# A change to a kernel

A Trainium2 kernel in Tile for eight cores. Each change is traced through the code before it is run; then its result is given, and at the end why.

## The inputs

From the reference program:

~~~python
D_MODEL = 2048
BATCH = 1
SEQ = 256
DEPTH = 1
CHUNK = 64
M_WIDTH = D_MODEL // 2
R_WIDTH = D_MODEL - M_WIDTH
M_HEADS = 4
M_HEAD_DIM = M_WIDTH // M_HEADS
R_BLOCKS = 8
R_BLOCK_DIM = R_WIDTH // R_BLOCKS
CONV_WIDTH = 4
LRU_C = 8.0
N_GROUPS = 4
EXPERTS_PER_GROUP = 8
N_EXPERTS = N_GROUPS * EXPERTS_PER_GROUP
TOP_K = 2
D_EXPERT = D_MODEL // 4
MOE_BLOCK = 128
EPS = 1e-6
IN_SPLITS = [M_WIDTH, M_WIDTH, M_WIDTH, M_WIDTH, M_HEADS, M_HEADS, R_WIDTH, R_WIDTH]
IN_WIDTH = sum(IN_SPLITS)
kernel_name = 'hybrid_mlstm_rglru_hmoe_block'
_first_inputs = setup_float32
_narrow_inputs = setup_float32
~~~

The reference program's inputs, by name, type and shape, before any split over the cores:

~~~text
x: bfloat16 [1, 256, 2048]
c: bfloat16 [1, 2048]
w_ada: bfloat16 [1, 2048, 12288]
b_ada: bfloat16 [1, 12288]
w_in: bfloat16 [1, 2048, 6152]
b_gates: bfloat16 [1, 8]
conv_qk: bfloat16 [1, 4, 2048]
mh_norm_g: bfloat16 [1, 1024]
lru_conv_w: bfloat16 [1, 4, 1024]
lru_conv_b: bfloat16 [1, 1024]
w_lru_a: bfloat16 [1, 8, 128, 128]
b_lru_a: bfloat16 [1, 1024]
w_lru_x: bfloat16 [1, 8, 128, 128]
b_lru_x: bfloat16 [1, 1024]
lru_lambda: bfloat16 [1, 1024]
lru_norm_g: bfloat16 [1, 1024]
w_out: bfloat16 [1, 2048, 2048]
w_group: bfloat16 [1, 2048, 4]
b_group: bfloat16 [1, 4]
w_router: bfloat16 [1, 2048, 32]
b_router: bfloat16 [1, 32]
w_e_gate: bfloat16 [1, 32, 2048, 512]
w_e_up: bfloat16 [1, 32, 2048, 512]
w_e_down: bfloat16 [1, 32, 512, 2048]
final_g: bfloat16 [2048]
~~~

## The kernel

This version passes the check below. Parts that the changes do not touch are left out, as marked.

~~~python
import numpy as np
from contextlib import ExitStack
from concourse import bass, mybir
BF = mybir.dt.bfloat16
F32 = mybir.dt.float32
I32 = mybir.dt.int32
OP = mybir.AluOpType
AF = mybir.ActivationFunctionType
AX = mybir.AxisListType
A4 = ("core_a", "core_b")
A8 = ("core_a", "core_b", "hbm")
ALL = [list(range(8))]
EPS = 1e-6
LN64 = 4.1588830833596715
def input_shard_spec():
    return {
        "mh_norm_g": (None, A4),
        "lru_conv_w": (None, None, A4),
        "lru_conv_b": (None, A4),
        "b_lru_a": (None, A4),
        "b_lru_x": (None, A4),
        "lru_lambda": (None, A4),
# ... lines 23 to 30 left out
def kernel(tc, ins, outs):
    nc = tc.nc
    V, S, G, T, Y = nc.vector, nc.scalar, nc.gpsimd, nc.tensor, nc.sync
    NU = 5
    NF = 12
    tab = np.zeros((8, 192), np.float32)
    for r in range(8):
# ... lines 38 to 45 left out
        tab[r, 180:185] = [1, -12.5, 12.5, 1, 1]
    sel_tab = nc.inline_tensor(tab)
    with tc.sbuf_pool(name="cst", bufs=1) as cst, tc.sbuf_pool(name="wring", bufs=11) as wring, \
            tc.sbuf_pool(name="big", bufs=3) as big, tc.sbuf_pool(name="sm", bufs=2) as sm, \
            tc.psum_pool(name="pa", bufs=4) as pa, tc.psum_pool(name="pb", bufs=4) as pb:
        def bank(pool=pb):
            return pool.tile([128, 512], F32, name="bank")
        def wtile():
            return wring.tile([128, 4096], BF, name="w")
        def bigt(dt=BF):
            return big.tile([128, 4096], BF, name="bigt")
        cT = cst.tile([128, 16], BF, name="cT")
        Y.dma_start(out=cT[:], in_=ins["c"][0].rearrange("(p a) -> p a", a=16))
        x_sb = big.tile([128, 2, 2048], BF, name="bigt")
        xv = ins["x"][0].rearrange("(t p) c -> p t c", p=128)
        Y.dma_start(out=x_sb[:, 0], in_=xv[:, 0])
        Y.dma_start(out=x_sb[:, 1], in_=xv[:, 1])
        pid = nc.partition_id()
        h4 = pid // 2
        par = pid % 2
        ag1 = cst.tile([128, 8, 4], F32, name="ag1")
        agh = cst.tile([128, 8, 42], F32, name="agh")
        yall = cst.tile([128, 8, 2, 256], BF, name="yall")
        x1all = cst.tile([128, 8, 2, 256], BF, name="x1all")
        lgall = cst.tile([128, 8, 2, 37], F32, name="lgall")
        rs = yall
        fin = x1all
        fss = cst.tile([128, 8, 2], F32, name="fss")
        stream = []
        def dep(inst, other, sync=False):
            tc.add_manual_dep(inst.ins, other.ins.name, mybir.DependencyInfo(mybir.DependencyClass.Sync if sync else mybir.DependencyClass.NoSync, mybir.DependencyReason.DATA), reason="order")
        def bulk1(out, in_, free=False, **kw):
            if free:
                Y.dma_start(out=out, in_=in_, **kw)
                return
            d = Y.dma_start(out=out, in_=in_, **kw)
            if len(stream) >= 4:
                dep(d, stream[-4], True)
            stream.append(d)
        def bulk(out, in_, split, n=4, **kw):
            for q in range(n):
                if split == 1 and out.shape[1] == 2 and n == 4:
                    o, i = out[:, q // 2, (q % 2) * 1024:(q % 2 + 1) * 1024], in_[:, q // 2, (q % 2) * 1024:(q % 2 + 1) * 1024]
                else:
                    w = out.shape[1] // n
                    o, i = out[:, q * w:(q + 1) * w], in_[:, q * w:(q + 1) * w]
                bulk1(o, i, **kw)
        def table(name, after):
            p = S.preload_act_table_set(name)
            if after is not None:
                dep(p, after)
            return p
        brow2 = cst.tile([2, 256], BF, name="brow2")
        prow = cst.tile([14, 256], BF, name="prow")
        cq = ins["conv_qk"][0].rearrange("j (g c) -> j g c", g=2)
        Y.dma_start(out=prow[0:4, :], in_=cq[:, 0, bass.ds(h4 * 256, 256)])
        idf = cst.tile([128, 128], F32, name="idf")
        G.memset(idf[:], 0.0)
        G.affine_select(out=idf[:], in_=idf[:], compare_op=OP.not_equal, fill=1.0, base=0, pattern=[[-1, 128]], channel_multiplier=1)
        brow = cst.tile([6, 256], BF, name="brow")
        G.dma_start(out=brow[:], in_=ins["b_ada"][0].rearrange("(s r c) -> s r c", s=6, r=8)[:, bass.ds(pid, 1), :].rearrange("s r c -> s (r c)"))
        G.dma_start(out=brow2[:], in_=ins["b_ada"][0].rearrange("(s h r c) -> s h r c", s=6, h=4, r=2)[5, bass.ds(h4, 1)].rearrange("h r c -> (h r) c"))
        G.dma_start(out=prow[4:8, :], in_=cq[:, 1, bass.ds(h4 * 256, 256)])
        for i, n in enumerate(["mh_norm_g", "lru_conv_b", "b_lru_a", "b_lru_x", "lru_lambda", "lru_norm_g"]):
            G.dma_start(out=prow[8 + i:9 + i, :], in_=ins[n][:])
        G.dma_start(out=prow[0:4, :], in_=ins["lru_conv_w"][0], cond=par > 0)
        wav = ins["w_ada"][0].rearrange("(p a) (s r c) -> p a s r c", p=128, s=6, r=8)
        wada = {}
        def load_ada(s):
            t = wtile()
            v = t[:].rearrange("p (a c) -> p a c", c=256)
            bulk(v, wav[:, :, s, bass.ds(pid, 1), :].rearrange("p a r c -> p a (r c)"), 8)
            wada[s] = v
        load_ada(1)
        load_ada(0)
        wr = cst.tile([128, 2, 36], BF, name="wr")
        bg = cst.tile([1, 8], BF, name="bg")
        brt = cst.tile([1, 36], BF, name="brt")
        fgr = cst.tile([1, 256], BF, name="fgr")
        G.dma_start(out=fgr[:], in_=ins["final_g"][:].unsqueeze(0))
        wlr = cst.tile([128, 2, 2, 128], BF, name="wlr")
        oh = cst.tile([128, 192], F32, name="oh")
        xsh = cst.tile([128, 2, 256], BF, name="xsh")
        wiv = ins["w_in"][0].rearrange("(a p) c -> p a c", p=128)
        c0 = par * 4104
        def load_in(c, cond=None, n=4):
            t = wtile()
            v = t[:].rearrange("p (a c) -> p a c", c=256)
            kw = dict(n=n) if cond is None else dict(cond=cond, n=n, free=True)
            bulk(v, wiv[:, :, bass.ds(c, 256)], 8, **kw)
            return v
        evn = par < 1
        wA = load_in(h4 * 256 + c0)
        wB = load_in(h4 * 256 + c0 + 1024)
        wg = cst.tile([128, 16, 8], BF, name="wg")
        Y.dma_start(out=wg[:], in_=wiv[:, :, 4096:4104])
        G.dma_start(out=oh[:], in_=sel_tab[bass.ds(pid, 1), :].rearrange("o c -> (o c)").partition_broadcast(128))
        G.dma_start(out=bg[:], in_=ins["b_gates"][:])
        Y.dma_start(out=wlr[:, 0], in_=ins["w_lru_a"][0].rearrange("n c d -> c n d"), cond=par > 0)
        Y.dma_start(out=wlr[:, 1], in_=ins["w_lru_x"][0].rearrange("n c d -> c n d"), cond=par > 0)
        wC = load_in(h4 * 256 + 2048, evn, 1)
        wD = load_in(h4 * 256 + 3072, evn, 1)
        G.dma_start(out=wr[:, :, 0:4], in_=ins["w_group"][0].rearrange("(i p) c -> p i c", p=128))
        G.dma_start(out=wr[:, :, 4:36], in_=ins["w_router"][0].rearrange("(i p) c -> p i c", p=128))
        G.dma_start(out=brt[:, 0:4], in_=ins["b_group"][:])
        G.dma_start(out=brt[:, 4:36], in_=ins["b_router"][:])
        load_ada(3)
        for q, w in enumerate((wC, wD)):
            bulk(w, wav[:, :, 5, bass.ds(h4 * 2 + q, 1), :].rearrange("p a r c -> p a (r c)"), 8, n=1, free=True, cond=par > 0)
        load_ada(4)
        load_ada(2)
        wo_t = wtile()
        wo = wo_t[:].rearrange("p (a c) -> p a c", c=256)
        bulk(wo, ins["w_out"][0].rearrange("(a p) c -> p a c", p=128), 8)
        def load_whole(e, cond=None):
            kw = {} if cond is None else dict(cond=cond)
            tl = []
            for k, n_ in enumerate(("w_e_gate", "w_e_up", "w_e_down")):
                src = ins[n_][0][bass.ds(e, 1)].rearrange("r a b -> (r a) b").rearrange("(a p) f -> p a f", p=128)
                n = 8 if k < 2 else 2
                for q in range(2):
                    t = wtile()
                    v = t[:].rearrange("p (a f) -> p a f", a=n)
                    bulk(v, src[:, q * n:(q + 1) * n, :], n // 2, **kw)
                    tl.append(v)
            return tl
        def load_half(e, cond=None, pieces=4):
            kw = dict(n=pieces) if cond is None else dict(cond=cond, n=pieces)
            tl = []
            for k, n_ in enumerate(("w_e_gate", "w_e_up", "w_e_down")):
                src = ins[n_][0][bass.ds(e, 1)].rearrange("r a b -> (r a) b")
                t = wtile()
                if k < 2:
                    v = t[:].rearrange("p (a f) -> p a f", f=256)
                    bulk(v, src.rearrange("(a p) f -> p a f", p=128)[:, :, bass.ds(par * 256, 256)], 8, **kw)
                else:
                    v = t[:].rearrange("p (a f) -> p a f", f=2048)
                    bulk(v, src.rearrange("(h a p) f -> p h a f", p=128, a=2)[:, bass.ds(par, 1)].rearrange("p h a f -> p (h a) f"), 1, **kw)
                tl.append(v)
            return tl
        wex0 = load_whole(pid)
        wex1 = load_half(h4 + 8)
        idb = cst.tile([128, 128], BF, name="idb")
        V.tensor_copy(idb[:], idf[:])
        onef = cst.tile([128, 128], F32, name="onef")
        V.memset(onef[:], 1.0)
        zrow = cst.tile([1, 128], BF, name="zrow")
        V.memset(zrow[:], 0.0)
        oneb = cst.tile([128, 256], BF, name="oneb")
        V.memset(oneb[:], 1.0)
        e6 = cst.tile([6, 6, 2], BF, name="e6")
        V.memset(e6[:], 0.0)
        V.tensor_copy(e6[:, :, 0], idf[0:6, 0:6])
        upf = cst.tile([128, 128], F32, name="upf")
        G.affine_select(out=upf[:], in_=onef[:], compare_op=OP.is_ge, fill=0.0, base=0, pattern=[[1, 128]], channel_multiplier=-1)
        G.tensor_copy(xsh[:], x_sb[:, :, bass.ds(pid * 256, 256)])
        sub = cst.tile([128, 128], BF, name="sub")
        G.affine_select(out=sub[:], in_=oneb[:, 0:128], compare_op=OP.is_gt, fill=0.0, base=0, pattern=[[1, 128]], channel_multiplier=-1)
        neg = cst.tile([128, 128], F32, name="neg")
        V.tensor_scalar(neg[:], upf[:], -1e30, 1e30, OP.mult, OP.add)
        iot = cst.tile([128, 256], BF, name="iot")
        G.iota(iot[:], pattern=[[1, 256]], base=1, channel_multiplier=0, allow_small_or_imprecise_dtypes=True)
        epst = cst.tile([128, 3], F32, name="epst")
# ... lines 209 to 212 left out
        def rsq(out, ssum, scale, tb=None):
            i = S.activation(out, ssum, AF.Ln, bias=eps, scale=scale)
            if tb is not None:
                dep(i, tb)
            return S.activation(out, out, AF.Exp, scale=-0.5)
        with tc.collective(replica_groups=ALL, sems=11, shared_outs=[ag1[:], agh[:], yall[:], x1all[:], lgall[:], fss[:]]) as cc:
            ct = sm.tile([128, 16], F32, name="ct")
# ... lines 220 to 223 left out
            cs = sm.tile([128, 16], F32, name="cs")
            V.tensor_tensor(cs[:], ct[:], cT[:], OP.mult)
            chl = cst.tile([128, 16, 2], BF, name="chl")
            V.tensor_copy(chl[:, :, 0], cs[:])
            V.tensor_tensor(chl[:, :, 1], cs[:], chl[:, :, 0], OP.subtract)
            mod = cst.tile([128, 6, 2], F32, name="mod")
            def adaln(segs, after=None):
                p = bank()
                pv = p[:, 0:24].rearrange("p (s i k) -> p s i k", s=6, i=2)
                for s in segs:
                    for i in range(2):
                        m = T.matmul(pv[:, s, i, :], brow[:, i * 128:(i + 1) * 128], e6[:, s, :], start=True, stop=False)
                        if after is not None:
                            dep(m, after)
                        for a in range(16):
                            after_ = T.matmul(pv[:, s, i, :], wada[s][:, a, i * 128:(i + 1) * 128], chl[:, a, :], start=False, stop=(a == 15))
                lo, hi = min(segs), max(segs) + 1
                V.tensor_reduce(mod[:, lo:hi, :].rearrange("p s i -> p (s i)"), pv[:, lo:hi].rearrange("p s i k -> p (s i) k"), AX.X, OP.add)
                return after_
            ss = cst.tile([128, 3], F32, name="ss")
            rst = cst.tile([128, 2], F32, name="rst")
            sq = big.tile([128, 2, 2048], BF, name="bigt")
# ... lines 246 to 254 left out
            xT = xT_t[:].rearrange("p (a c) -> p a c", c=256)
            lastT = adaln([1])
            for g in range(4):
                pt = bank(pa)
                pv = pt[:].bitcast(BF).rearrange("p (a t c) -> p a t c", a=4, t=2)
                for k in range(4):
                    for t in range(2):
                        i = T.transpose(pv[:, k, t, :], xn[:, t, (4 * g + k) * 128:(4 * g + k + 1) * 128], idb[:])
                        if lastT is not None:
                            dep(i, lastT)
                        lastT = i
                if g % 2 == 0:
                    V.tensor_copy(xT_t[:, g * 1024:(g + 1) * 1024], pt[:].bitcast(BF))
                elif g == 1:
                    S.copy(xT_t[:, g * 1024:(g + 1) * 1024], pt[:].bitcast(BF))
                else:
                    V.tensor_copy(xT_t[:, 3072:3584], pt[:].bitcast(BF)[:, 0:512])
                    S.copy(xT_t[:, 3584:4096], pt[:].bitcast(BF)[:, 512:1024])
                if g == 1:
                    lastT = adaln([0], lastT)
            my1 = cst.tile([128, 4], F32, name="my1")
            V.tensor_scalar(my1[:, 0:2], mod[:, 1, :], 1.0, None, OP.add)
            V.tensor_copy(my1[:, 2:4], mod[:, 0, :])
            inc = cc.remote_dma_broadcast_einops(ag1[:], my1[:], remote_sem=cc.sems[0], repeat="R p f -> S p R f")
            mxs = ExitStack()
            mx = mxs.enter_context(tc.sbuf_pool(name="mx", bufs=1, reuse_waits="tile"))
            pc = cst.tile([128, 2, 14], F32, name="pc")
            ptp = bank()
            for i in range(2):
                lastP = T.transpose(ptp[:].bitcast(BF)[:, i * 14:(i + 1) * 14], prow[:, i * 128:(i + 1) * 128], idb[0:14, 0:14])
                dep(lastP, lastT)
                lastT = lastP
            V.tensor_copy(pc[:].rearrange("p i c -> p (i c)"), ptp[:].bitcast(BF)[:, 0:28])
            warm = bank()
            for _ in range(9):
                i = T.matmul(warm[:, 0:256], idb[:], xT[:, 0], start=True, stop=True)
                dep(i, lastT)
                lastT = i
            dg = mx.tile([128, 2, 2, 4, 128], BF, name="dg")
            for k in range(2):
# ... lines 295 to 297 left out
            rawA = mx.tile([128, 2, 259], BF, name="rawA")
            rawB = mx.tile([128, 2, 259], BF, name="rawB")
# ... lines 300 to 310 left out
            ls = cst.tile([128, 2], F32, name="ls")
            lab = sm.tile([128, 2], F32, name="lab")
            lamf = V.scalar_tensor_tensor(lab[:], pc[:, :, 12], -1.0, pc[:, :, 12], OP.mult, OP.max)
            S.activation(lab[:], lab[:], AF.Exp, scale=-1.0)
            lastlam = S.activation(lab[:], lab[:], AF.Ln, bias=onef[:, 0:1])
            V.scalar_tensor_tensor(ls[:], pc[:, :, 12], 0.0, lab[:], OP.min, OP.subtract)
            V.tensor_scalar(ls[:], ls[:], 4.0, None, OP.mult)
            dep(lamf, lasth)
            def inproj(w, raw, after, mid=None):
                ps = [bank(pa), bank(pa)]
                for a in range(16):
                    for i in range(2):
                        m = T.matmul(ps[i][:, 0:256], w[:, a, i * 128:(i + 1) * 128], hnT[:, a], start=(a == 0), stop=(a == 15))
                        if after is not None:
                            dep(m, after)
                            after = None
                    if a == 9 and mid is not None:
                        after = mid(m)
                V.tensor_copy(raw[:, 0, 3:259], ps[0][:, 0:256])
                S.copy(raw[:, 1, 3:259], ps[1][:, 0:256])
                return m
            def conv(k, raw, p, after=None):
                for i in range(2):
                    for j in range(4):
                        m = T.matmul(p[:, i * 256:(i + 1) * 256], dg[:, k, i, j, :], raw[:, i, j:j + 256], start=(j == 0), stop=(j == 3))
                        if after is not None:
                            dep(m, after)
                            after = None
                return m
            m = inproj(wA, rawA, lastT)
            gp = bank()
            for t in range(2):
                dep(T.matmul(gp[:, t * 8:t * 8 + 8], oneb[0:1, 0:128], bg[0:1, :], start=True, stop=False), m)
                for a in range(16):
                    m = T.matmul(gp[:, t * 8:t * 8 + 8], hnT[:, a, t * 128:(t + 1) * 128], wg[:, a, :], start=False, stop=(a == 15))
            cvA = bank()
            m = conv(0, rawA, cvA, m)
            ysend = cst.tile([128, 2, 256], BF, name="ysend")
            payh = cst.tile([128, 42], F32, name="payh")
            G.memset(payh[:], 0.0)
            gm = mx.tile([128, 2, 2, 4], F32, name="gm")
            V.tensor_tensor(gm[:].rearrange("p t k c -> p (t k) c"), gp[:, 0:16].rearrange("p (t c) -> p t c", c=4),
                            oh[:, 32:36].unsqueeze(1).broadcast_to([128, 4, 4]), OP.mult)
            gif = mx.tile([128, 2, 2], F32, name="gif")
            V.tensor_reduce(gif[:].rearrange("p t k -> p (t k)"), gm[:].rearrange("p t k c -> p (t k) c"), AX.X, OP.add)
            ig, fg = gif[:, :, 0], gif[:, :, 1]
            lf = mx.tile([128, 2], F32, name="lf")
            ab = mx.tile([128, 2], F32, name="ab")
            V.scalar_tensor_tensor(ab[:], fg, -1.0, fg, OP.mult, OP.max)
            S.activation(ab[:], ab[:], AF.Exp, scale=-1.0)
            tb = table("exp_and_others", S.activation(ab[:], ab[:], AF.Ln, bias=onef[:, 0:1]))
            dep(tb, lastlam)
            tbu = tb
            V.scalar_tensor_tensor(lf[:], fg, 0.0, ab[:], OP.min, OP.subtract)
            lfb = mx.tile([128, 2, 128], F32, name="lfb")
            for t in range(2):
                V.tensor_scalar(lfb[:, t], onef[:], lf[:, t:t + 1], None, OP.mult)
            fp = bank()
            def cums(after):
                dep(T.matmul(fp[:, 0:1], upf[:], lf[:, 0:1], start=True, stop=True), after)
                T.matmul(fp[:, 1:2], onef[:], lf[:, 0:1], start=True, stop=False)
                T.matmul(fp[:, 1:2], upf[:], lf[:, 1:2], start=False, stop=True)
                T.matmul(fp[:, 256:384], lfb[:, 0], upf[:], start=True, stop=True)
                T.matmul(fp[:, 384:512], lfb[:, 0], onef[:], start=True, stop=False)
                return T.matmul(fp[:, 384:512], lfb[:, 1], upf[:], start=False, stop=True)
            m = inproj(wB, rawB, m, cums)
            xr = mx.tile([128, 2, 256], F32, name="xr")
            xrb = mx.tile([128, 2, 256], BF, name="xrb")
# ... lines 379 to 381 left out
            ac = mx.tile([128, 2], F32, name="ac")
            V.tensor_tensor(ac[:], ig, fp[:, 0:2], OP.subtract)
            acb = mx.tile([128, 2], F32, name="acb")
            V.tensor_scalar(acb[:], ac[:], -LN64, None, OP.add)
            dgA = mx.tile([128, 2, 128], F32, name="dgA")
            for t in range(2):
                V.tensor_scalar(dgA[:, t], idf[:], ac[:, t:t + 1], None, OP.mult)
            wrf = cst.tile([128, 2, 36], F32, name="wrf")
            G.tensor_copy(wrf[:], wr[:])
            b8 = cst.tile([1, 36], F32, name="b8")
            G.tensor_scalar(b8[:], brt[:], 0.125, None, OP.mult)
            with tc.If(evn) as cnd:
# ... lines 394 to 396 left out
                zer = mx.tile([128, 256], F32, name="zer")
                V.memset(zer[:], 0.0)
                M = mx.tile([128, 256], F32, name="M")
                V.tensor_tensor_scan(M[:], ap[:, 0:256], zer[:], 0.0, OP.max, OP.max)
                X = mx.tile([128, 3, 128], F32, name="X")
# ... lines 402 to 404 left out
                E = mx.tile([128, 3, 128], F32, name="E")
                dep(S.activation(E[:, 0:2], X[:, 0:2], AF.Exp, bias=acb[:, 0:1], scale=-1.0), tb)
                S.activation(E[:, 2], X[:, 2], AF.Exp, bias=acb[:, 1:2], scale=-1.0)
                emb = mx.tile([128, 256], F32, name="emb")
# ... lines 409 to 413 left out
                for k, p in enumerate((cvA, cvB)):
                    th = mx.tile([128, 512], F32, name=f"th{k}")
                    lastk = S.activation(th[:], p[:], AF.Tanh, scale=0.5)
                    dep(lastk, tb)
                    qt = mx.tile([128, 2, 256], BF, name=f"qk{k}")
# ... lines 419 to 421 left out
                va = mx.tile([128, 2, 256], BF, name="va")
# ... lines 423 to 436 left out
                P = mx.tile([128, 3, 128], BF, name="P")
                V.tensor_tensor(P[:].rearrange("p a c -> p (a c)"), sp[:, 0:384], E[:].rearrange("p a c -> p (a c)"), OP.mult)
                og = mx.tile([128, 2, 256], F32, name="og")
                gh = mx.tile([128, 2], F32, name="gh")
                V.tensor_scalar(gh[:], pc[:, :, 8], 0.5, None, OP.mult)
                def oproj(i, lo, hi, p, after):
                    for a in range(lo, hi):
                        m = T.matmul(p[:, 0:256], wD[:, a, i * 128:(i + 1) * 128], hnT[:, a], start=(a == 0), stop=(a == 15))
                        if after is not None:
                            dep(m, after)
                            after = None
                    return m
# ... lines 449 to 454 left out
                den = mx.tile([128, 256], F32, name="den")
                d2 = mx.tile([128, 256], BF, name="d2")
# ... lines 457 to 462 left out
                nsq = mx.tile([128, 2, 256], BF, name="nsq")
# ... lines 464 to 477 left out
                ng = mx.tile([128, 2, 256], F32, name="nog")
# ... lines 479 to 491 left out
            with cnd.Else():
                hb = mx.tile([128, 2, 2], F32, name="hb")
# ... lines 494 to 496 left out
                for k in range(2):
                    p = bank()
                    tt = mx.tile([128, 2, 256], F32, name=f"tg{k}")
                    for i in range(2):
# ... lines 501 to 503 left out
                        prev = ii
                    tg.append(tt)
                p = bank()
                pv = p[:, 0:8].rearrange("p (q i k) -> p q i k", q=2, i=2)
                for q, w in enumerate((wC, wD)):
                    for i in range(2):
                        T.matmul(pv[:, q, i, :], brow2[:, i * 128:(i + 1) * 128], e6[0:2, q, :], start=True, stop=False)
                        for a in range(16):
                            T.matmul(pv[:, q, i, :], w[:, a, i * 128:(i + 1) * 128], chl[:, a, :], start=False, stop=(a == 15))
                V.tensor_reduce(payh[:, 38:42], pv.rearrange("p q i k -> p (q i) k"), AX.X, OP.add)
                la = tg[0]
                aa = mx.tile([128, 2, 256], F32, name="og")
                for i in range(2):
                    V.tensor_scalar(la[:, i], la[:, i], 1.0, ls[:, i:i + 1], OP.add, OP.mult)
                gr = rawB[:, :, 3:259]
                ge = mx.tile([128, 2, 256], F32, name="th0")
                gq = mx.tile([128, 2, 256], F32, name="th1")
                V.scalar_tensor_tensor(gq[:], gr, 0.044715, gr, OP.mult, OP.mult)
                V.scalar_tensor_tensor(gq[:], gq[:], 1.0, gr, OP.add, OP.mult)
                tl_ = mx.tile([128, 2, 256], F32, name="tl")
# ... lines 524 to 540 left out
                ysq = mx.tile([128, 2, 256], BF, name="nsq")
                sp = bank()
                rr = mx.tile([128, 2, 256], F32, name="nog")
                for i in range(2):
# ... lines 545 to 551 left out
                    V.scalar_tensor_tensor(ysend[:, i], yr[:, i], pc[:, i, 13:14], rr[:, i], OP.mult, OP.mult)
            mxs.close()
            lts = ExitStack()
            lt = lts.enter_context(tc.sbuf_pool(name="lt", bufs=2, reuse_waits="tile"))
            inc = cc.remote_dma_broadcast_einops(yall[:], ysend[:], remote_sem=cc.sems[1], repeat="R p i c -> S p R i c")
            lastT = adaln([3])
            shb = lt.tile([128, 2, 128], F32, name="shb2", bufs=1)
            for i in range(2):
                V.tensor_scalar(shb[:, i], onef[:], mod[:, 3, i:i + 1], None, OP.mult)
            V.tensor_copy(payh[:, 0:2], mod[:, 3, :])
            lastT = adaln([4], lastT)
            p = bank()
            dep(T.matmul(p[:, 0:36], onef[0:1, :], b8[:], start=True, stop=False), lastT)
            for i in range(2):
                lastT = T.matmul(p[:, 0:36], shb[:, i], wrf[:, i, :], start=False, stop=(i == 1))
            S.copy(payh[:, 2:38], p[:, 0:36])
            inch = cc.remote_dma_broadcast_einops(agh[:], payh[:], remote_sem=cc.sems[2], repeat="R p f -> S p R f")
            sc2 = cst.tile([128, 2], F32, name="sc2")
            V.tensor_scalar(sc2[:], mod[:, 4, :], 1.0, None, OP.add)
            wsc = cst.tile([128, 2, 36], F32, name="wsc")
            for i in range(2):
                V.tensor_scalar(wsc[:, i], wrf[:, i], sc2[:, i:i + 1], None, OP.mult)
            lastT = adaln([2], lastT)
            xshT = cst.tile([128, 2, 256], F32, name="xshT")
            pxt = bank()
            for i in range(2):
                for t in range(2):
                    m = T.transpose(pxt[:].bitcast(BF)[:, i * 256 + t * 128:i * 256 + (t + 1) * 128], xsh[:, t, i * 128:(i + 1) * 128], idb[:])
                    dep(m, lastT)
                    lastT = m
            V.tensor_copy(xshT[:].rearrange("p i c -> p (i c)"), pxt[:].bitcast(BF)[:, 0:512])
            warm = bank()
            for _ in range(7):
                m = T.matmul(warm[:], idb[:], hnT[:, 0:2].rearrange("p a c -> p (a c)"), start=True, stop=True)
                dep(m, lastT)
                lastT = m
            cc.wait_inc(cc.sems[1], inc, acquire=[yall[:]])
            x1T = cst.tile([128, 2, 256], F32, name="x1T")
            x1b = cst.tile([128, 2, 256], BF, name="x1b")
            sqT = lt.tile([128, 2, 256], F32, name="sqT", bufs=1)
            xsT = lt.tile([128, 2, 256], BF, name="xsT", bufs=1)
            pay = cst.tile([128, 2, 37], F32, name="pay")
            for i in range(2):
                p = bank()
                for k in range(16):
                    r, q = k // 2, k % 2
                    a = r + q if r % 2 == 0 else 8 + (r - 1) + q
                    m = T.matmul(p[:, 0:256], wo[:, a, i * 128:(i + 1) * 128], yall[:, r, q, :], start=(k == 0), stop=(k == 15))
                    if i == 0 and k == 0:
                        dep(m, lastT)
                V.scalar_tensor_tensor(x1T[:, i], p[:, 0:256], mod[:, 2, i:i + 1], xshT[:, i], OP.mult, OP.add)
                lsq = S.activation(sqT[:, i], x1T[:, i], AF.Square)
                V.tensor_scalar(xsT[:, i], x1T[:, i], sc2[:, i:i + 1], None, OP.mult)
            p3 = [bank(pa), bank(pa)]
            for i in range(2):
                for t in range(2):
                    m_ = T.matmul(p3[i][:, t * 37:t * 37 + 36], x1T[:, i, t * 128:(t + 1) * 128], wsc[:, i, :], start=True, stop=True)
                    if i == 0 and t == 0:
                        dep(m_, m)
                for t in range(2):
                    m = T.matmul(p3[i][:, t * 37 + 36:t * 37 + 37], sqT[:, i, t * 128:(t + 1) * 128], onef[:, 0:1], start=True, stop=True)
                if i == 0:
                    V.tensor_copy(pay[:].rearrange("p t c -> p (t c)"), p3[0][:, 0:74])
            V.tensor_tensor(pay[:].rearrange("p t c -> p (t c)"), p3[1][:, 0:74], pay[:].rearrange("p t c -> p (t c)"), OP.add)
            incl = cc.remote_dma_broadcast_einops(lgall[:], pay[:], remote_sem=cc.sems[4], repeat="R p t c -> S p R t c")
            p2 = bank()
            for t in range(2):
                for i in range(2):
                    m_ = T.transpose(p2[:].bitcast(BF)[:, t * 256 + i * 128:t * 256 + (i + 1) * 128], xsT[:, i, t * 128:(t + 1) * 128], idb[:])
                    dep(m_, m)
                    m = m_
            tbr = table("natural_log_exp_and_others", lsq)
            S.copy(x1b[:].rearrange("p t c -> p (t c)"), p2[:].bitcast(BF)[:, 0:512])
            inc = cc.remote_dma_broadcast_einops(x1all[:], x1b[:], remote_sem=cc.sems[3], repeat="R p t c -> S p R t c")
            cc.wait_inc(cc.sems[2], inch, acquire=[agh[:]])
            x1 = lt.tile([128, 2, 256], F32, name="x1", bufs=1)
            gfb = lt.tile([128, 512], F32, name="gfb", bufs=1)
            g2b, fgb = gfb[:, 0:256], gfb[:, 256:512]
            g2c = cst.tile([128, 2], F32, name="g2c")
            G.tensor_copy(g2c[:], agh[:, bass.ds(h4 * 2 + 1, 1), bass.ds(par * 2 + 38, 2)].rearrange("p o c -> p (o c)"))
            p = bank(pa)
            for t in range(2):
                for i in range(2):
                    m_ = T.transpose(p[:, (t * 2 + i) * 128:(t * 2 + i + 1) * 128], x1T[:, i, t * 128:(t + 1) * 128], idf[:])
                    dep(m_, m)
                    m = m_
            S.copy(x1[:].rearrange("p t c -> p (t c)"), p[:])
            dgt = lt.tile([128, 2, 128], F32, name="dgt", bufs=1)
            for i in range(2):
                G.tensor_scalar(dgt[:, i], idf[:], g2c[:, i:i + 1], None, OP.mult)
            warm = bank()
            for _ in range(9):
                m_ = T.matmul(warm[:], idb[:], hnT[:, 0:2].rearrange("p a c -> p (a c)"), start=True, stop=True)
                dep(m_, m)
                m = m_
            P8 = [bank(pa) for _ in range(4)] + [bank() for _ in range(4)]
            rot = [0]
            def nxt():
                rot[0] += 1
                return P8[5 + rot[0] % 3]
            lb = lt.tile([128, 36], F32, name="lb", bufs=1)
            V.tensor_reduce(lb[:], agh[:, :, 2:38].rearrange("p r c -> p c r"), AX.X, OP.add)
            cc.wait_inc(cc.sems[4], incl, acquire=[lgall[:]])
            lg = lt.tile([128, 2, 37], F32, name="lg", bufs=1)
            V.tensor_reduce(lg[:].rearrange("p t c -> p (t c)"), lgall[:].rearrange("p r t c -> p (t c) r"), AX.X, OP.add)
            r2 = cst.tile([128, 2], F32, name="r2")
            rsq(r2[:], lg[:, :, 36], 1.0 / 2048, tbr)
            L = lt.tile([128, 2, 36], F32, name="L", bufs=1)
            lgb = lt.tile([128, 2], BF, name="lgb", bufs=1)
# ... lines 661 to 664 left out
            for t in range(2):
                V.scalar_tensor_tensor(L[:, t], lg[:, t, 0:36], r2[:, t:t + 1], lb[:], OP.mult, OP.add)
            gx = lt.tile([128, 2], F32, name="gx", bufs=1)
            V.tensor_reduce(gx[:], L[:, :, 0:4], AX.X, OP.max)
            ge = lt.tile([128, 2, 4], F32, name="gexp", bufs=1)
            V.tensor_tensor(ge[:], L[:, :, 0:4], gx[:].unsqueeze(2).broadcast_to([128, 2, 4]), OP.subtract)
            pen = lt.tile([128, 2, 4], F32, name="pen", bufs=1)
            V.tensor_scalar(pen[:], ge[:], 0.0, -1e30, OP.is_lt, OP.mult)
            S.activation(ge[:], ge[:], AF.Exp)
            Lm = lt.tile([128, 2, 4, 8], F32, name="Lm", bufs=1)
            for t in range(2):
                V.tensor_tensor(Lm[:, t], L[:, t, 4:36].rearrange("p (g e) -> p g e", g=4), pen[:, t].unsqueeze(2).broadcast_to([128, 4, 8]), OP.add)
            m8 = lt.tile([128, 2, 8], F32, name="m8", bufs=1)
            for t in range(2):
                V.max(m8[:, t], Lm[:, t].rearrange("p g e -> p (g e)"))
            sel = lt.tile([128, 2, 32], F32, name="sel", bufs=1)
            selb = lt.tile([128, 2, 32], BF, name="selb", bufs=1)
# ... lines 682 to 698 left out
            psel = lt.tile([128, 2, 32], F32, name="psel", bufs=1)
            V.scalar_tensor_tensor(psel[:].rearrange("p t e -> p (t e)"), pp[:, 0:64], 1.0, sel[:].rearrange("p t e -> p (t e)"), OP.add, OP.mult)
            ps_ = lt.tile([128, 2, 6], F32, name="ps_", bufs=1)
            ws = lt.tile([128, 2, 6], F32, name="ws", bufs=1)
            t8 = lt.tile([128, 2, 8], F32, name="t8", bufs=1)
# ... lines 704 to 706 left out
            Sel = lt.tile([128, 6, 2, 128], BF, name="Sel", bufs=1)
            Wsl = lt.tile([128, 6, 2, 128], BF, name="Wsl", bufs=1)
            def select(j, after=None):
                for t in range(2):
                    i = V.tensor_scalar(Sel[:, j, t], iot[:, 0:128], ps_[:, t, j:j + 1], r2[:, t:t + 1], OP.is_equal, OP.mult)
                    if after is not None:
                        dep(i, after)
                return i
            lsel = select(0)
            t32 = lt.tile([128, 2, 32], F32, name="t32", bufs=1)
            oh32 = oh[:, 140:172].unsqueeze(1).broadcast_to([128, 2, 32])
            cnt = lt.tile([128, 32], F32, name="cnt", bufs=1)
            dep(V.tensor_copy(cnt[:], pp[:, 64:96]), lsel)
            fi = lt.tile([1, 16], F32, name="fi", bufs=1)
            tk = lt.tile([1, 2, 32], F32, name="tk", bufs=1)
# ... lines 722 to 727 left out
            ci0 = cst.tile([1, 2], I32, name="ci0")
            lci0 = V.tensor_copy(ci0[:], fi[:, 0:2])
            big_ = lt.tile([128, 32], F32, name="big_", bufs=1)
            i = V.tensor_scalar(big_[:], cnt[:], 128.0, None, OP.is_gt)
            dep(i, lci0)
            ne = lt.tile([128, 32], F32, name="ne", bufs=1)
            V.scalar_tensor_tensor(ne[:], cnt[:], 0.0, oh[:, 76:108], OP.is_gt, OP.mult)
            V.tensor_tensor(ne[:], ne[:], big_[:], OP.add)
            cum = lt.tile([128, 32], F32, name="cum", bufs=1)
            V.tensor_tensor_scan(cum[:], onef[:, 0:32], ne[:], 0.0, OP.mult, OP.add)
            beg = lt.tile([128, 32], F32, name="beg", bufs=1)
            V.tensor_tensor(beg[:], cum[:], ne[:], OP.subtract)
            qq = lt.tile([128, NU], F32, name="qq", bufs=1)
# ... lines 741 to 743 left out
            def perU(a, p=128):
                return a.unsqueeze(1).broadcast_to([p, NU, 32])
            U = lt.tile([128, NU, 32], F32, name="U", bufs=1)
            kk = lt.tile([128, NU, 32], F32, name="kk", bufs=1)
# ... lines 748 to 751 left out
            U = lt.tile([128, 4, 32], F32, name="U4", bufs=1)
# ... lines 753 to 755 left out
            ci = cst.tile([1, 16], I32, name="ci")
            ti = lt.tile([1, 4, 32], F32, name="ti", bufs=1)
            V.tensor_tensor(ti[:], U[0:1, 0:4], oh[0:1, 44:76].unsqueeze(1).broadcast_to([1, 4, 32]), OP.mult)
            V.tensor_reduce(fi[:, 8:12], ti[:], AX.X, OP.add)
            V.tensor_reduce(fi[:, 12:13], U[0:1, 1], AX.X, OP.add)
            V.tensor_reduce(fi[:, 13:14], U[0:1, 2:4].rearrange("p u e -> p (u e)"), AX.X, OP.add)
            lci = V.tensor_copy(ci[:, 8:16], fi[:, 8:16])
            i = V.tensor_scalar(kk[:], kk[:], 1.0, 128.0, OP.subtract, OP.mult)
            dep(i, lci)
            V.tensor_tensor(kk[:], kk[:], perU(oh[:, 108:140]), OP.add)
            off = lt.tile([128, NU], F32, name="off", bufs=1)
            V.tensor_tensor(kk[:], kk[:], Uk[:], OP.mult)
            V.tensor_reduce(off[:], kk[:], AX.X, OP.add)
            V.tensor_tensor(off[:, 2:3], off[:, 2:3], off[:, 3:4], OP.add)
            V.tensor_copy(off[:, 3:4], off[:, 4:5])
            tj = lt.tile([1, 4, 32], F32, name="tj", bufs=1)
            V.tensor_tensor(tj[:], U[0:1, 0:4], cnt[0:1, :].unsqueeze(1).broadcast_to([1, 4, 32]), OP.mult)
            V.tensor_reduce(fi[:, 2:6], tj[:], AX.X, OP.add)
            V.tensor_tensor(fi[:, 2:6], fi[:, 2:6], off[0:1, 0:4], OP.subtract)
            V.tensor_scalar(fi[:, 2:6], fi[:, 2:6], 32.0, 128.0, OP.max, OP.min)
            ci2 = cst.tile([1, 4], I32, name="ci2")
            lci2 = V.tensor_copy(ci2[:], fi[:, 2:6])
            eid = Y.value_load(ci[0:1, 8:9], min_val=0, max_val=31)
            wexu = [load_whole(eid)]
            nwY = Y.value_load(ci[0:1, 12:13], min_val=0, max_val=1)
            eid = Y.value_load(ci[0:1, 9:10], min_val=0, max_val=31)
            wexu.append(load_whole(eid, nwY > 0))
            nhY = Y.value_load(ci[0:1, 13:14], min_val=0, max_val=2)
            wexh = []
            for u in range(2):
                eid = Y.value_load(ci[0:1, 10 + u:11 + u], min_val=0, max_val=31)
                wexh.append(load_half(eid, nhY > u, 2))
            nm = lt.tile([128, 2], F32, name="nm", bufs=1)
            V.tensor_scalar(nm[:], m8[:, :, 0], -1.0, None, OP.mult)
            Pe = lt.tile([128, 2, 32], F32, name="Pe", bufs=1)
            es = lt.tile([128, 2], F32, name="es", bufs=1)
            gs = lt.tile([128, 2], F32, name="gs", bufs=1)
            dep(V.tensor_reduce(gs[:], ge[:], AX.X, OP.add), lsel)
            for t in range(2):
                lastexp = S.activation(Pe[:, t], Lm[:, t].rearrange("p g e -> p (g e)"), AF.Exp, bias=nm[:, t:t + 1])
                i = V.scalar_tensor_tensor(Pe[:, t], sel[:, t], 1.0, Pe[:, t], OP.mult, OP.mult, accum_out=es[:, t:t + 1])
                dep(i, lsel)
            tbs = table("silu_and_others", lastexp)
            S.copy(gfb[:], lg2[:])
            V.tensor_tensor(es[:], es[:], gs[:], OP.mult)
            V.reciprocal(es[:], es[:])
# ... lines 802 to 804 left out
            acc = lt.tile([128, 2, 2048], BF, name="acc", bufs=1)
            snd_t = lt.tile([128, 4096], BF, name="snd", bufs=1)
            yl = lt.tile([128, 2, 2048], BF, name="yl", bufs=1)
            pcl = lt.tile([128, 2, 2, 128], BF, name="pcl", bufs=1)
            regs = {}
            def shape_of(j):
                src = ci0[0:1, j:j + 1] if j < 2 else ci2[0:1, j - 2:j - 1]
                cv = T.value_load(src, min_val=32, max_val=128)
                rg = T.shape_register(3 + j % 2)
                regs[j] = (rg, T.move_shape([rg], [[(1, cv)]]))
            def dmm(j, o, l, rr_, **kw):
                if j < 0:
                    return T.matmul(o, l, rr_, **kw)
                rg, mv = regs[j]
                m = T.matmul(o.shape_from_register(rg), l, rr_.shape_from_register(rg), **kw)
                tc.add_manual_dep(m.ins, mv.ins.name, mybir.DependencyInfo(mybir.DependencyClass.NoSync, mybir.DependencyReason.DATA), reason="shape")
                return m
            def evict(o, p, c):
                if c % 2:
                    return V.tensor_copy(o, p[:])
                return S.copy(o, p[:])
# ... lines 826 to 848 left out
            def slotT(j, out, pt):
                for t in range(2):
                    T.transpose(pt[:].bitcast(BF)[:, t * 128:(t + 1) * 128], Wsl[:, j, t, :], idb[:])
                V.tensor_copy(out.rearrange("p t c -> p (t c)"), pt[:].bitcast(BF)[:, 0:256])
            def addacc(c, t):
                p = nxt()
                for b in range(2):
                    T.matmul(p[:], pcl[:, b, t, :], yl[:, b, c * 512:(c + 1) * 512], start=(b == 0), stop=(b == 1))
                evict(acc[:, t, c * 512:(c + 1) * 512], p, t)
            def fold(b, c, t):
                p = nxt()
                o = acc[:, t, c * 512:(c + 1) * 512]
                T.matmul(p[:], pcl[:, b, t, :], yl[:, b, c * 512:(c + 1) * 512], start=True, stop=True)
                V.tensor_tensor(o, o, p[:], OP.add)
            def expert(j, wg_, nh, wd):
# ... lines 864 to 875 left out
                hh = lt.tile([128, 4, 128], BF, name="hh")
# ... lines 877 to 879 left out
                for k in range(2):
# ... lines 881 to 887 left out
                    if k == 0:
                        si = lt.tile([128, 512], F32, name="si", bufs=1)
# ... lines 890 to 926 left out
            def wsel(j):
                for t in range(2):
                    V.tensor_scalar(Wsl[:, j, t], iot[:, 0:128], ps_[:, t, j:j + 1], ws[:, t, j:j + 1], OP.is_equal, OP.mult)
# ... lines 930 to 932 left out
            def late(last):
                for t in range(2):
                    tm = lt.tile([128, 4, 32], F32, name="tm", bufs=2)
                    i = V.tensor_tensor(tm[:], U[:], psel[:, t].unsqueeze(1).broadcast_to([128, 4, 32]), OP.mult)
                    dep(i, lci2)
                    dep(i, last)
                    V.tensor_reduce(ps_[:, t, 2:6], tm[:], AX.X, OP.add)
                    V.tensor_tensor(ps_[:, t, 2:6], ps_[:, t, 2:6], off[:, 0:4], OP.subtract)
                for t in range(2):
                    tw = lt.tile([128, 4, 32], F32, name="tm", bufs=2)
                    V.tensor_tensor(tw[:], U[:], Pe[:, t].unsqueeze(1).broadcast_to([128, 4, 32]), OP.mult)
                    V.tensor_reduce(ws[:, t, 2:6], tw[:], AX.X, OP.add)
# ... lines 945 to 948 left out
            def whole(u):
                wu = wexu[u]
                if u:
                    shape_of(u + 2)
                expert(u + 2, lambda k, a: wu[2 * k + a // 8][:, a % 8], 4, lambda ht: wu[4 + ht // 2][:, ht % 2])
            def half(u):
                wu = wexh[u]
                shape_of(u + 4)
                expert(u + 4, lambda k, a: wu[k][:, a], 2, lambda ht: wu[2][:, ht])
# ... lines 958 to 987 left out
            zb = cst.tile([128, 2, 256], BF, name="zb")
            zs = cst.tile([128, 2], F32, name="zs")
            ob = big.tile([128, 2, 2048], BF, name="bigt")
            ov = outs[0][0].rearrange("(t p) c -> p t c", p=128)
            incs = []
            for t in range(2):
# ... lines 994 to 997 left out
                z = lt.tile([128, 256], F32, name="z")
                V.tensor_tensor(z[:], p[:, 0:256], g2b, OP.mult)
                V.tensor_tensor(z[:], z[:], x1[:, t], OP.add)
                dmp = lt.tile([128, 256], BF, name="dmp", bufs=1)
# ... lines 1002 to 1010 left out
            for t in range(2):
                inc, inc2 = incs[t]
                cc.wait_inc(cc.sems[9 + t], inc2, acquire=[fss[:, :, t:t + 1]])
                fs = lt.tile([128, 1], F32, name="fs")
                V.tensor_reduce(fs[:], fss[:, :, t], AX.X, OP.add)
                fr = lt.tile([128, 1], F32, name="fr")
# ... lines 1017 to 1026 left out
~~~

## The check

Each version is built for the chip and then run in the instruction-level simulator with its race detector on. The run must end, and the outputs must be finite and agree with the reference within bounds. A version can fail by a data race, a semaphore race, a deadlock, NaN or inf, wrong values, a read of memory that it has not written, or a refusal by the build. The simulator fills memory that was never written with NaN and refuses most reads of bytes that still belong to an earlier tile. Tile gives a tile its slot at its first write; tiles of one tag take their slots in the order in which the code first writes them, while other ready work may be reordered; a deadlock over slots is found when the kernel is built.

## Change 1, to the kernel above

~~~diff
--- before.py
+++ after.py
@@ -55,7 +55,7 @@
         def bigt(dt=BF):
             return big.tile([128, 4096], BF, name="bigt")
         cT = cst.tile([128, 16], BF, name="cT")
-        Y.dma_start(out=cT[:], in_=ins["c"][0].rearrange("(p a) -> p a", a=16))
+        S.dma_start(out=cT[:], in_=ins["c"][0].rearrange("(p a) -> p a", a=16))
         x_sb = big.tile([128, 2, 2048], BF, name="bigt")
         xv = ins["x"][0].rearrange("(t p) c -> p t c", p=128)
         Y.dma_start(out=x_sb[:, 0], in_=xv[:, 0])
@@ -64,7 +64,7 @@
         h4 = pid // 2
         par = pid % 2
         ag1 = cst.tile([128, 8, 4], F32, name="ag1")
-        agh = cst.tile([128, 8, 42], F32, name="agh")
+        agh = cst.tile([128, 8, 7], F32, name="agh")
         yall = cst.tile([128, 8, 2, 256], BF, name="yall")
         x1all = cst.tile([128, 8, 2, 256], BF, name="x1all")
         lgall = cst.tile([128, 8, 2, 37], F32, name="lgall")
@@ -139,7 +139,8 @@
         wB = load_in(h4 * 256 + c0 + 1024)
         wg = cst.tile([128, 16, 8], BF, name="wg")
         Y.dma_start(out=wg[:], in_=wiv[:, :, 4096:4104])
-        G.dma_start(out=oh[:], in_=sel_tab[bass.ds(pid, 1), :].rearrange("o c -> (o c)").partition_broadcast(128))
+        ohr = cst.tile([1, 192], F32, name="ohr")
+        G.dma_start(out=ohr[:], in_=sel_tab[bass.ds(pid, 1), :])
         G.dma_start(out=bg[:], in_=ins["b_gates"][:])
         Y.dma_start(out=wlr[:, 0], in_=ins["w_lru_a"][0].rearrange("n c d -> c n d"), cond=par > 0)
         Y.dma_start(out=wlr[:, 1], in_=ins["w_lru_x"][0].rearrange("n c d -> c n d"), cond=par > 0)
@@ -157,7 +158,7 @@
         wo_t = wtile()
         wo = wo_t[:].rearrange("p (a c) -> p a c", c=256)
         bulk(wo, ins["w_out"][0].rearrange("(a p) c -> p a c", p=128), 8)
-        def load_whole(e, cond=None):
+        def load_whole(e, cond=None, mid=None):
             kw = {} if cond is None else dict(cond=cond)
             tl = []
             for k, n_ in enumerate(("w_e_gate", "w_e_up", "w_e_down")):
@@ -168,6 +169,8 @@
                     v = t[:].rearrange("p (a f) -> p a f", a=n)
                     bulk(v, src[:, q * n:(q + 1) * n, :], n // 2, **kw)
                     tl.append(v)
+                if k == 0 and mid is not None:
+                    mid()
             return tl
         def load_half(e, cond=None, pieces=4):
             kw = dict(n=pieces) if cond is None else dict(cond=cond, n=pieces)
@@ -285,6 +288,11 @@
                 dep(lastP, lastT)
                 lastT = lastP
             V.tensor_copy(pc[:].rearrange("p i c -> p (i c)"), ptp[:].bitcast(BF)[:, 0:28])
+            p = bank()
+            lastP = T.matmul(p[:, 0:192], onef[0:1, :], ohr[:], start=True, stop=True)
+            dep(lastP, lastT)
+            lastT = lastP
+            S.copy(oh[:], p[:, 0:192])
             warm = bank()
             for _ in range(9):
                 i = T.matmul(warm[:, 0:256], idb[:], xT[:, 0], start=True, stop=True)
@@ -346,7 +354,7 @@
             cvA = bank()
             m = conv(0, rawA, cvA, m)
             ysend = cst.tile([128, 2, 256], BF, name="ysend")
-            payh = cst.tile([128, 42], F32, name="payh")
+            payh = cst.tile([128, 7], F32, name="payh")
             G.memset(payh[:], 0.0)
             gm = mx.tile([128, 2, 2, 4], F32, name="gm")
             V.tensor_tensor(gm[:].rearrange("p t k c -> p (t k) c"), gp[:, 0:16].rearrange("p (t c) -> p t c", c=4),
@@ -510,7 +518,7 @@
                         T.matmul(pv[:, q, i, :], brow2[:, i * 128:(i + 1) * 128], e6[0:2, q, :], start=True, stop=False)
                         for a in range(16):
                             T.matmul(pv[:, q, i, :], w[:, a, i * 128:(i + 1) * 128], chl[:, a, :], start=False, stop=(a == 15))
-                V.tensor_reduce(payh[:, 38:42], pv.rearrange("p q i k -> p (q i) k"), AX.X, OP.add)
+                V.tensor_reduce(payh[:, 3:7], pv.rearrange("p q i k -> p (q i) k"), AX.X, OP.add)
                 la = tg[0]
                 aa = mx.tile([128, 2, 256], F32, name="og")
                 for i in range(2):
@@ -555,16 +563,13 @@
             lt = lts.enter_context(tc.sbuf_pool(name="lt", bufs=2, reuse_waits="tile"))
             inc = cc.remote_dma_broadcast_einops(yall[:], ysend[:], remote_sem=cc.sems[1], repeat="R p i c -> S p R i c")
             lastT = adaln([3])
-            shb = lt.tile([128, 2, 128], F32, name="shb2", bufs=1)
-            for i in range(2):
-                V.tensor_scalar(shb[:, i], onef[:], mod[:, 3, i:i + 1], None, OP.mult)
             V.tensor_copy(payh[:, 0:2], mod[:, 3, :])
             lastT = adaln([4], lastT)
             p = bank()
-            dep(T.matmul(p[:, 0:36], onef[0:1, :], b8[:], start=True, stop=False), lastT)
+            dep(T.matmul(p[0:36, 0:1], b8[:], onef[0:1, 0:1], start=True, stop=False), lastT)
             for i in range(2):
-                lastT = T.matmul(p[:, 0:36], shb[:, i], wrf[:, i, :], start=False, stop=(i == 1))
-            S.copy(payh[:, 2:38], p[:, 0:36])
+                lastT = T.matmul(p[0:36, 0:1], wrf[:, i, :], mod[:, 3, i:i + 1], start=False, stop=(i == 1))
+            S.copy(payh[0:36, 2:3], p[0:36, 0:1])
             inch = cc.remote_dma_broadcast_einops(agh[:], payh[:], remote_sem=cc.sems[2], repeat="R p f -> S p R f")
             sc2 = cst.tile([128, 2], F32, name="sc2")
             V.tensor_scalar(sc2[:], mod[:, 4, :], 1.0, None, OP.add)
@@ -628,7 +633,7 @@
             gfb = lt.tile([128, 512], F32, name="gfb", bufs=1)
             g2b, fgb = gfb[:, 0:256], gfb[:, 256:512]
             g2c = cst.tile([128, 2], F32, name="g2c")
-            G.tensor_copy(g2c[:], agh[:, bass.ds(h4 * 2 + 1, 1), bass.ds(par * 2 + 38, 2)].rearrange("p o c -> p (o c)"))
+            G.tensor_copy(g2c[:], agh[:, bass.ds(h4 * 2 + 1, 1), bass.ds(par * 2 + 3, 2)].rearrange("p o c -> p (o c)"))
             p = bank(pa)
             for t in range(2):
                 for i in range(2):
@@ -639,6 +644,16 @@
             dgt = lt.tile([128, 2, 128], F32, name="dgt", bufs=1)
             for i in range(2):
                 G.tensor_scalar(dgt[:, i], idf[:], g2c[:, i:i + 1], None, OP.mult)
+            lbc = lt.tile([36, 1], F32, name="lbc", bufs=1)
+            V.tensor_reduce(lbc[:], agh[0:36, :, 2:3].rearrange("p r c -> p c r"), AX.X, OP.add)
+            lbb = lt.tile([36, 128], F32, name="lbb", bufs=1)
+            V.tensor_scalar(lbb[:], onef[0:36, :], lbc[:], None, OP.mult)
+            p = bank(pa)
+            m_ = T.matmul(p[:, 0:36], lbb[:], idf[0:36, 0:36], start=True, stop=True)
+            dep(m_, m)
+            m = m_
+            lb = lt.tile([128, 36], F32, name="lb", bufs=1)
+            S.copy(lb[:], p[:, 0:36])
             warm = bank()
             for _ in range(9):
                 m_ = T.matmul(warm[:], idb[:], hnT[:, 0:2].rearrange("p a c -> p (a c)"), start=True, stop=True)
@@ -649,8 +664,6 @@
             def nxt():
                 rot[0] += 1
                 return P8[5 + rot[0] % 3]
-            lb = lt.tile([128, 36], F32, name="lb", bufs=1)
-            V.tensor_reduce(lb[:], agh[:, :, 2:38].rearrange("p r c -> p c r"), AX.X, OP.add)
             cc.wait_inc(cc.sems[4], incl, acquire=[lgall[:]])
             lg = lt.tile([128, 2, 37], F32, name="lg", bufs=1)
             V.tensor_reduce(lg[:].rearrange("p t c -> p (t c)"), lgall[:].rearrange("p r t c -> p (t c) r"), AX.X, OP.add)
@@ -776,10 +789,12 @@
             ci2 = cst.tile([1, 4], I32, name="ci2")
             lci2 = V.tensor_copy(ci2[:], fi[:, 2:6])
             eid = Y.value_load(ci[0:1, 8:9], min_val=0, max_val=31)
-            wexu = [load_whole(eid)]
-            nwY = Y.value_load(ci[0:1, 12:13], min_val=0, max_val=1)
-            eid = Y.value_load(ci[0:1, 9:10], min_val=0, max_val=31)
-            wexu.append(load_whole(eid, nwY > 0))
+            later = []
+            def more():
+                later.append(Y.value_load(ci[0:1, 12:13], min_val=0, max_val=1))
+                later.append(Y.value_load(ci[0:1, 9:10], min_val=0, max_val=31))
+            wexu = [load_whole(eid, mid=more)]
+            wexu.append(load_whole(later[1], later[0] > 0))
             nhY = Y.value_load(ci[0:1, 13:14], min_val=0, max_val=2)
             wexh = []
             for u in range(2):
~~~

### Trace

1. The hunks in order.
 - `cT` load: moves from the `Y` queue to the `S` queue.
 - `agh`: [128,8,42] becomes [128,8,7].
 - `oh`: its broadcast DMA becomes a one-row DMA into a new `cst` tile `ohr` [1,192].
 - `load_whole`: gains a `mid` callback, called after `k == 0`.
 - After `pc`: a K=1 matmul into a `pb` bank, then `S.copy(oh[:], p[:, 0:192])`.
 - `payh`: [128,42] becomes [128,7], and the Else reduce goes to columns 3:7.
 - `shb` is removed. The router bias is now computed as a column in `p[0:36, 0:1]` and sent as `payh[0:36, 2:3]`.
 - `g2c`: index base 38 becomes 3.
 - New `lbc` and `lbb`, a matmul into a `pa` bank, and an `S.copy` into `lb`. The old `lb` reduce is removed.
 - Two `value_load`s on `Y` move into the callback `more`.

2. `cT` on `S`. A plain copy is allowed from the ACT queue, as the Trainium skill on DMA says (HWDGE is issued from SP or ACT). `cT` is written once, and its printed reader is `V.tensor_tensor(cs[:], ct[:], cT[:], OP.mult)`. Tile derives that wait from the tile access, whichever queue issues the DMA. This one closes at once.

3. `ohr`. `sel_tab[bass.ds(pid, 1), :]` is [1,192], and so is the tile. It is float32 to float32, so there is no cast. Its reader is `T.matmul(p[:, 0:192], onef[0:1, :], ohr[:], start=True, stop=True)`. The stationary operand is [1,128] and the moving one [1,192], so K=1, M=128, N=192, and the output is 768 bytes of a 2 KiB bank. Both operands start at partition 0. `onef` is written by `V.memset(onef[:], 1.0)` earlier in the code. Row m of the output is 1.0 × ohr, the same row on every partition, as the broadcast gave.

4. Is `oh` read before it is now written? The printed readers are `oh[:, 32:36]` in `gm`, then columns 44:76, 76:108, 108:140 and 140:172 in the routing. All come after the new copy in the code. The left-out lines between the allocation of `oh` and the copy (209 to 212, 220 to 223, 246 to 254) sit within the eps constants, the silu of `c` and the norm of `x`. They cannot be checked, but their printed neighbours do not use `oh`. Columns 180:185 hold five values, which matches `NU = 5` in the routing. No early read shows.

5. Can the added matmul stall the PE for ever? It waits for the `ohr` DMA and, through `dep(lastP, lastT)`, for the last `prow` transpose. The DMA stands in the Pool queue after input loads that need no PE result. `lastT = lastP` then orders the nine warm matmuls behind it. The bank comes from `pb` with 4 slots: `ptp` is freed by the copy into `pc`, this bank by `S.copy`, and `warm` follows. The banks `gp`, `cvA`, `fp` and `cvB` come later. The ACT copy depends only on that matmul. No cycle forms.

6. `payh` columns. `G.memset(payh[:], 0.0)` covers all 128×7. Else writes `payh[:, 3:7]`, four values for q,i in 2×2. `V.tensor_copy(payh[:, 0:2], mod[:, 3, :])` writes 0:2. `S.copy(payh[0:36, 2:3], p[0:36, 0:1])` writes column 2 on rows 0 to 35; rows 36 to 127 keep zero. Every byte sent is written. On even cores columns 3:7 are zero, but the reader takes `h4 * 2 + 1`, an odd core. `par * 2 + 3` gives 3 or 5, so the reads are 3:5 or 5:7, inside 7. The pattern `"R p f -> S p R f"` is [128,7] into [128,8,7]. Rows are 28 bytes; `my1` already sends 16-byte rows by the same call.

7. The column bias. First matmul: `b8[:]` [1,36] stationary, `onef[0:1, 0:1]` moving, output [36,1]. Then for i=0 and i=1: `wrf[:, i, :]` [128,36] against `mod[:, 3, i:i + 1]` [128,1], output [36,1]. Each sum is b8[n] + Σ wrf[k,i,n]·mod[k,3,i], which is what `shb` spread over all rows before. Would the half-filled quadrant spoil accumulation? The PSUM rule clears bits over the bank and quadrants written by the first matmul, here partitions 0 to 63, and all three matmuls have the same output. The copy reads only rows 0:36. All operands are float32, and `fp[:, 0:1]` already uses a one-column float32 output. Removing `shb` removes two DVE writes; `mod[:, 3]` is still ordered before the PE by its own tile dependency.

8. The new `lb`. `agh[0:36, :, 2:3]` rearranged is [36,1,8]; the reduce over X gives [36,1], the shape of `lbc`. `lbb[k, m] = lbc[k]`, shape [36,128]. The matmul with `idf[0:36, 0:36]` has K=36, M=128, N=36: p[m,n] = Σ_k lbc[k]·idf[k,n] = lbc[n]. That is the old `lb`: `brt` scaled by 0.125 eight times plus the eight partial products, on every partition. The bias is not counted eight times over.

9. Is `agh` acquired for the new read? `cc.wait_inc(cc.sems[2], inch, acquire=[agh[:]])` stands above it, before `g2c`; the removed reduce had the same wait. No later write to `agh` is printed.

10. Could the PE waiting on `lbc` block a peer? The PE now needs all cores' `payh`. Each core sends `payh` before waiting on `yall`, and the work that produces `payh` precedes these matmuls. The sends of `pay` and `x1b` also come earlier in the code. The new matmul is tied after the x1T transposes by `dep(m_, m)`. Nothing feeding `agh` needs it, so there is no cross-core cycle.

11. PSUM slots in `pa`: `p3[0]`, `p3[1]`, the transpose bank and the `lb` bank make four. Each has a reader that frees it (the copy and add into `pay`, `S.copy` into `x1`, `S.copy` into `lb`). `P8` then takes four `pa` tiles with first writes after these. ACT reading PSUM is legal. The Copy sits between the table load `tbr` and `rsq`; the Trainium skill on ScalarE lists copy among the functions present in every set, so it forces no switch.

12. `load_whole(eid, mid=more)`. At k=0 two `bulk` calls run, then `more` appends `ci[12]` as later[0] and `ci[9]` as later[1]; k=1 and k=2 go on with the first `eid`. `load_whole(later[1], later[0] > 0)` takes the expert and the condition in the right order. The ranges are kept, `ci[8:16]` is already written by `lci`, and `more` runs once. Ring order and the `stream[-4]` chain are unchanged. Three register values are live together, a small number.

13. Space. `ohr` adds 768 bytes and `lbb` 512 with a small `lbc`; `agh` drops 1120, `payh` 140 and `shb` 1024. The total falls.

14. No fault is established. The riskiest new access is `agh[0:36, :, 2:3]`, closed by the acquire on `cc.sems[2]` and by the memset plus the row copy into `payh`. What remains is an unseen early reader of `oh`, or an unseen use of the old `agh` columns. The forecast is a pass.

Verdict before the run: it passes the check (chance of passing: 86 in 100).

### Result

The version passed the check.

## Why change 1 passed

A near version read memory that it had not written, or went out of bounds:

~~~text
concourse.bass_interp.WorkerFailure: Worker process crashed during simulation: 1 (exit code 1), 2 (exit code 1), 3 (exit code 1), 4 (exit code 1), 5 (exit code 1), 7 (exit code 1), 8 (exit code 1)
Worker 1 raised RuntimeError: Attempt to read data for sbuf tensor oh_166 (id: 25) accessed memory that's uninitialized
(The other workers' errors are in this exception's `raised`, and on stderr.)
~~~

From that version to this one:

~~~diff
--- before.py
+++ after.py
@@ -289,4 +289,9 @@
                 lastT = lastP
             V.tensor_copy(pc[:].rearrange("p i c -> p (i c)"), ptp[:].bitcast(BF)[:, 0:28])
+            p = bank()
+            lastP = T.matmul(p[:, 0:192], onef[0:1, :], ohr[:], start=True, stop=True)
+            dep(lastP, lastT)
+            lastT = lastP
+            S.copy(oh[:], p[:, 0:192])
             warm = bank()
             for _ in range(9):
@@ -567,9 +572,4 @@
             S.copy(payh[0:36, 2:3], p[0:36, 0:1])
             inch = cc.remote_dma_broadcast_einops(agh[:], payh[:], remote_sem=cc.sems[2], repeat="R p f -> S p R f")
-            p = bank()
-            m = T.matmul(p[:, 0:192], onef[0:1, :], ohr[:], start=True, stop=True)
-            dep(m, lastT)
-            lastT = m
-            S.copy(oh[:], p[:, 0:192])
             sc2 = cst.tile([128, 2], F32, name="sc2")
             V.tensor_scalar(sc2[:], mod[:, 4, :], 1.0, None, OP.add)
~~~

The easiest place to break was `oh`. A broadcast DMA used to fill it early; now it is filled only by `S.copy(oh[:], p[:, 0:192])`, after a matmul of `onef[0:1, :]` with `ohr`. Tile takes dependencies from accesses as the code traces them, so a reader traced before the writer has no write to wait for. The message fits that rule.

The first printed reader is the `gm` multiply, with `oh[:, 32:36].unsqueeze(1).broadcast_to([128, 4, 4])`. In this version the copy stands right after the copy into `pc`, ahead of that multiply.

In the near version the same matmul and copy stood after the `inch` broadcast, later in the code than `gm`. Its message names `oh_166` as uninitialized; it does not name the reading instruction, which is likely the `gm` multiply. The two versions differ only in where this block stands, so its place decides the result.

The narrowed payload also holds. `G.memset(payh[:], 0.0)` covers rows 36 to 127 of column 2, and `acquire=[agh[:]]` on `cc.sems[2]` stands before the `lbc` reduce. By default `wait_inc` holds no engine: it makes this core's later accesses to `agh` wait for the count.

On a chip. No chip run of this version is shown, and a pass in the simulator leaves that open.

The trace in hindsight. Step 4 decided it: the printed readers of `oh`, `gm` first, follow the copy. Its doubt about left-out lines before the copy is settled by the clean run, as is step 14's about old `agh` columns. Step 10 is true but loose at "The PE now needs all cores' `payh`": the removed `lb` reduce already read every core's `agh` and fed the routing whose results the PE uses, so the need is not new; only its place is earlier. Its words "before waiting on `yall`" hold in code order. Step 13 recounted: `agh` falls by 8 × 35 × 4 = 1120 bytes, `payh` by 140, `shb` by 1024, against 768 plus 512 plus a small `lbc`; the total does fall. Step 4 rested partly on left-out lines.

To carry over. When a tile's fill is moved from an early DMA to a later compute copy, list every reader of the tile and check that the new write stands before the first of them in the code.
